# A change to a kernel

A Trainium2 kernel in raw Bass. Each change is traced through the code before it is run; then its result is given, and at the end why.

## The inputs

From the reference program:

~~~python
D_MODEL = 2048
BATCH = 1
SEQ = 256
DEPTH = 1
MLA_HEADS = 8
MLA_Q_RANK = 512
MLA_KV_RANK = 256
MLA_NOPE_DIM = 128
MLA_ROPE_DIM = 64
MLA_QK_DIM = MLA_NOPE_DIM + MLA_ROPE_DIM
MLA_V_DIM = 128
MLA_WIDTH = MLA_HEADS * MLA_V_DIM
ROPE_THETA = 10000.0
Q_BLOCK = 128
NEG_INF = -1e30
GLA_HEADS = 4
GLA_VALUE_DIM = D_MODEL // 2
GLA_KEY_DIM = GLA_VALUE_DIM // 2
GLA_HEAD_K = GLA_KEY_DIM // GLA_HEADS
GLA_HEAD_V = GLA_VALUE_DIM // GLA_HEADS
GLA_GATE_RANK = 16
GLA_GATE_TAU = 16.0
GLA_CHUNK = 64
MIX_WIDTH = MLA_WIDTH + GLA_VALUE_DIM
IN_SPLITS = (MLA_Q_RANK, MLA_KV_RANK, MLA_ROPE_DIM,
             GLA_KEY_DIM, GLA_KEY_DIM, GLA_VALUE_DIM, GLA_GATE_RANK, GLA_VALUE_DIM)
IN_COLS = sum(IN_SPLITS)
D_FF = -(-8 * D_MODEL // (3 * 256)) * 256
N_MOD = 6
RMS_EPS = 1e-6
N_MEM = 256
NSA_HEADS = 16
NSA_GROUPS = 4
NSA_HPG = NSA_HEADS // NSA_GROUPS
HEAD_DIM = 64
NSA_WIDTH = NSA_HEADS * HEAD_DIM
KV_WIDTH = NSA_GROUPS * HEAD_DIM
CMP_LEN = 32
CMP_STRIDE = 16
def setup_inputs(seed=0):
    out = dict(first_inputs(seed))
    for name, value in second_inputs(seed + 1).items():
        if name != "x":
            out[name + "_2"] = value
    return out
def setup_inputs(seed=0):
    import zlib
    import numpy as np
    out = dict(_drawn_inputs(seed))
    spreads = {}
    factors = {'g_pre_mix': 2.747,
     'g_post_mix': 4.431,
     'g_q': 8.0,
     'g_kv': 7.691,
     'g_gla': 15.135,
     'g_pre_ffn': 4.171,
     'g_post_ffn': 18.768,
     'rel_bias_2': 2.868,
     'ln_mix_pre_2': 4.563,
     'ln_mix_post_2': 4.875,
     'ln_x_pre_2': 5.249,
     'ln_x_post_2': 14.878,
     'ln_mem_2': 3.442,
     'ln_ffn_pre_2': 3.566,
     'ln_ffn_post_2': 17.056,
     'cmp_pe_2': 24.174,
     'pool_scale_2': 5.413}
    for name, (base, spread) in spreads.items():
        noise = np.random.default_rng([zlib.crc32(name.encode()), seed]).standard_normal(out[name].shape)
        drawn = base * np.exp(spread * noise) if base else spread * noise
        out[name] = __import__('jax').numpy.asarray(drawn.astype(out[name].dtype))
    for name, factor in factors.items():
        out[name] = (out[name] * factor).astype(out[name].dtype)
    return out
~~~

## The kernel

This version passes the check below. Parts that the changes do not touch are left out, as marked.

~~~python
from contextlib import ExitStack, contextmanager
import numpy as np
import concourse.bass as bass
from concourse import mybir
F32 = mybir.dt.float32
F32R = mybir.dt.float32r
I32 = mybir.dt.int32
U32 = mybir.dt.uint32
ACT = mybir.ActivationFunctionType
ALU = mybir.AluOpType
AX = mybir.AxisListType
P = 128
SEQ, D, RB = 256, 2048, 2
KT = D // P
EPS = 1e-6
NEG = -1e30
MH, QR, KVR, NOPE, ROPE, VD = 8, 512, 256, 128, 64, 128
QKD = NOPE + ROPE
HALF = ROPE // 2
GH, GK, GV, CH = 4, 128, 256, 64
GKEY, GVAL, GR = GH * GK, GH * GV, 16
NCH = SEQ // CH
Z_CQ, Z_CKV, Z_KR = 0, QR, QR + KVR
Z_QG = Z_KR + ROPE
Z_KG = Z_QG + GKEY
Z_VG = Z_KG + GKEY
Z_AG = Z_VG + GVAL
Z_RG = Z_AG + GR
ZW = Z_RG + GVAL
ZCH = [(Z_VG + 640, 400), (Z_QG, GKEY), (Z_KG, GKEY), (Z_VG, 320), (Z_VG + 320, 320), (0, 416), (416, 416), (Z_RG, 512), (Z_RG + 512, 512)]
ZN = len(ZCH)
NH, NG, HD = 16, 4, 64
HPG = NH // NG
KVW = NG * HD
CL, CS, CHID = 32, 16, 128
# ... lines 36 to 52 left out
POOL_BANK = (2, 3, 6, 7)
# ... lines 54 to 58 left out
FN = DFF // 512
FN_ADA = KT // 4
ZK = 3
# ... lines 62 to 70 stand in the diff
TWO_PI_PARTS = (6.28125, 0.0019350051879882812, 3.019916050561733e-07)
MAGIC = 12582912.0
C_ID, C_TRI, C_REV, C_ONE, C_FLIP, C_MASK, C_INVF = 0, 128, 256, 384, 512, 640, 1024
# ... lines 74 to 102 left out
class Slabs:
# ... lines 104 to 120 left out
    def raws(self, ahead=0):
        return self.plus(self.raw + ahead, self.praw)
# ... lines 123 to 126 left out
    def next(self, linear=True):
        self.raw += 1
        self.lin += linear
class Chain:
    def __init__(self, eng, sem):
        self.eng, self.sem, self.n = eng, sem, 0
    def __call__(self, ins):
# ... lines 134 to 140 stand in the diff
GAIN0 = {name: sum(m[1] for m in TURNS[:k] if m[2] == 1) for k, (name, _, _) in enumerate(TURNS)}
HI0 = {name: sum(m[1] * (2 if m[2] == 2 else 1) for m in TURNS[:k]) for k, (name, _, _) in enumerate(TURNS)}
WIDE = {name for name, n, _ in TURNS if n == 8}
LOW = {"cq", "ckv"}
GAINED = {name for name, _, kind in TURNS if kind == 1}
NORMS = ["x", "mem", "cq", "ckv", "o", "f1", "y1", "z2", "mix", "xq", "xo", "f2", "y2"]
POST = ["o", "y1", "mix", "xo", "y2"]
CHUNKS = [("xkv", 2), ("zin", ZN), ("uq", 3), ("uv", 2), ("wout", 4), ("zin2", 2 * Z2N), ("mix", 4), ("xq", 1), ("xo", 4)]
CHUNK0 = {name: sum(n for _, n in CHUNKS[:k]) for k, (name, _) in enumerate(CHUNKS)}
def turn_bank(name, b):
    if name in LOW:
# ... lines 152 to 157 stand in the diff
def build(nc, A, out):
    ctx = ExitStack()
    with ctx:
        named = {}
        def S(name):
            if name not in named:
                named[name] = ctx.enter_context(nc.semaphore(name))
            return named[name]
# ... lines 166 to 170 left out
        def at(name, shape, offset, dt=F32):
            return nc.alloc_sbuf_tensor_at(name, shape, dt, offset=offset)
        raw = sb("raw", [P, 4, 2048])
        wh = sb("wh", [P, 2, 2048], F32R)
        wl = sb("wl", [P, 2, 2048], F32R)
        X = sb("X", [P, RB, D])
        xt0 = base[0]
        XTh = sb("XTh", [P, KT, SEQ], F32R)
        xt1 = base[0]
        XTl = sb("XTl", [P, KT, SEQ], F32R)
        xkT = sb("xkT", [P, XH, SEQ])
        xv = sb("xv", [P, RB, XH * XD])
        zb = base[0]
# ... lines 184 to 187 left out
        CON = sb("CON", [P, CONST_W])
        vT = sb("vT", [P, P])
        bT = sb("bT", [P, P])
        modA = sb("modA", [P, 4, KT])
        gT = sb("gT", [P, KT])
        cT = sb("cT", [P, KT])
        nstat = sb("nstat", [P, len(NORMS), 3, RB])
# ... lines 195 to 206 left out
        Z = at("Z", [P, RB, ZW], zb)
        Z2 = at("Z2", [P, RB, Z2W], zb)
        ROWB = at("ROWB", [P, RB, D], zb)
        MEM = at("MEM", [P, RB, D], xt0)
        XS = at("XS", [P, KT, SEQ], zb + 4 * 4096)
        HROW = at("HROW", [P, RB, 512], zb + 4 * 4096)
        SIL = at("SIL", [P, RB, 512], zb + 4 * 5120)
        JUNK = at("JUNK", [P, D], zb + 4 * 8192)
        TMP = at("TMP", [P, 2, 512], zb + 4 * 10240)
        HTh = at("HTh", [P, 4, SEQ], zb + 4 * 11264, F32R)
        HTl = at("HTl", [P, 4, SEQ], zb + 4 * 12288, F32R)
# ... lines 218 to 223 stand in the diff
        BROW = at("BROW", [P, P], zb + 4 * 13056)
        G = at("G", [P, D], misc)
        XN = at("XN", [P, RB, D], xt1)
        XG = at("XG", [P, KT, SEQ], xt1)
# ... lines 228 to 230 left out
        PB = [ctx.enter_context(nc.psum_tensor(f"bank{b}", [P, 512], F32)) for b in range(8)]
        ident = CON[:, C_ID:C_ID + P]
        tri = CON[:, C_TRI:C_TRI + P]
        rev = CON[:, C_REV:C_REV + P]
        ones = CON[:, C_ONE:C_ONE + P]
        flip = CON[:, C_FLIP:C_FLIP + P]
        mask3 = CON[:, C_MASK:C_MASK + 3 * P]
# ... lines 238 to 260 left out
        qrow = [at(f"qrow{r}", [P, MH, QKD], (xt0, xt1)[r] + 4 * 1536) for r in range(RB)]
        kTn = [at(f"kTn{r}", [P, 4, SEQ], (xt0, xt1)[r] + 4 * 3072) for r in range(2)]
        vrow = at("vrow", [P, RB, MH * VD], misc + 4 * 2048)
        qTs = at("qTs", [P, 2, 512], misc + 4 * 4096)
        krT = at("krT", [ROPE, SEQ], zb + 4 * 11264)
        prob = at("prob", [P, 2, 384], zb + 4 * 11520)
        probT = at("probT", [P, 2, 384], zb + 4 * 12288)
# ... lines 268 to 315 left out
        slab_done, hi_made, slab_used, chunk_out = S("slab_done"), S("hi_made"), S("slab_used"), S("chunk_out")
        landed = [S(f"slab_landed{k}") for k in range(4)]
        @block.sync
        def _(sp):
# ... lines 320 to 332 left out
            def ada(v, k):
                slab(W["w_ada"][:, k, v * D:(v + 1) * D], (D,), False)
            def cols(w, s, c0, width):
                slab(W[w][:, 4 * s:4 * s + 4, c0:c0 + width], (4, width))
# ... lines 337 to 387 left out
            for c in range(3):
                cols("w_uq", 0, 512 * c, 512)
            ada(3, ADA_FIRST)
# ... lines 391 to 402 stand in the diff
                        slab(W["w_ada"][:, bass.ds(st.i * 4 + q, 1), 5 * D:6 * D], (1, D), False)
                def part(w, j):
                    for s in range(4):
                        src = bass.ds(j * 512, 512) if st.i is not None else slice(j * 512, j * 512 + 512)
                        slab(W[w][:, 4 * s:4 * s + 4, src], (4, 512))
                def part_down(j):
                    for n in range(4):
                        src = bass.ds(j * 4, 4) if st.i is not None else slice(j * 4, j * 4 + 4)
# ... lines 411 to 481 left out
            rows = out.rearrange("(r p) n -> p r n", p=P)
# ... lines 483 to 487 left out
        def _(act):
            st = Slabs()
            def f(out_, in_, func, name, **kw):
                act.activation(out_, in_, func, **kw).then_inc(S(name), 1)
            def hi(width=2048):
                act.wait_ge(landed[st.raw % 4], st.landed())
                if st.lin >= 2:
                    act.wait_ge(slab_used, st.lins(-1))
                act.activation(wh[:, st.lin % 2, 0:width], raw[:, st.raw % 4, 0:width], ACT.Copy).then_inc(hi_made, 1)
                st.next()
            def skip(n=1):
                for _ in range(n):
# ... lines 500 to 521 stand in the diff
                act.wait_ge(S("squared"), RB * j + RB)
                f(nstat[:, j, 1, :], nstat[:, j, 0, :], ACT.Sqrt, "rooted", scale=1.0 / D, bias=eps[:, 0:1])
            def norm_rows(name, src, dst, blocks=1):
# ... lines 525 to 528 left out
            def turn_hi(name, dst, k0=0, gain=None, between=None, groups=None):
                for b in groups or range(TURN_N[name]):
                    g = TURN0[name] + b
                    if between and b in (4, 6):
                        between()
                    if gain is not None:
                        act.wait_ge(S("turned"), g + 1)
                        for k in range(2):
                            kt = 2 * b + k
                            f(dst[:, k0 + kt, :], PB[turn_bank(name, b)][:, SEQ * k:SEQ * k + SEQ], ACT.Copy, "turn_hi",
                              scale=gain[:, kt:kt + 1])
                        continue
                    if name in GAINED:
                        act.wait_ge(S("gained"), GAIN0[name] + b + 1)
                        src = TMP[:, g % 2, :] if name != "x" else XS[:, 2 * b:2 * b + 2, :].rearrange("p t n -> p (t n)")
# ... lines 544 to 549 stand in the diff
            def chunk_evac(c, dst, width, scale=1.0, done=None, it=None):
                act.wait_ge(slab_used, done)
                for r in range(RB):
                    act.activation(dst(r), PB[2 * (c % 2) + r][:, 0:width], ACT.Copy, scale=scale(r) if callable(scale) else scale)\
                        .then_inc(chunk_out, 1)
# ... lines 555 to 640 left out
            def gla_squares(h):
                act.wait_ge(S("gla_o"), h + 1)
# ... lines 643 to 649 stand in the diff
                return lambda r: Z[:, r, c0:c0 + n]
            for n in range(ZR):
                hi(4 * ZCH[ZK + n // 4][1])
# ... lines 653 to 670 left out
                    gla_squares(0)
                    gla_squares(1)
# ... lines 673 to 679 stand in the diff
            hi()
            turn_hi("cq", XTh, gain=vT[:, V_GQ:V_GQ + 4])
            z_evac(ZN - 1, st.lin - 1)
            turn_hi("ckv", XTh, 4, gain=vT[:, V_GKV:V_GKV + 2])
            gla_squares(3)
            act.wait_ge(S("gla_sq"), RB * GH)
            f(gst[:, 1, :, :], gst[:, 0, :, :], ACT.Sqrt, "gla_root", scale=1.0 / GV, bias=eps[:, 0:1])
            for c in range(3):
                hi()
                if c:
                    skip()
                chunk_evac(CHUNK0["uq"] + c, lambda r: qrow[r][:, :, :].rearrange("p h d -> p (h d)")[:, 512 * c:512 * c + 512],
                           512, scale=QKD ** -0.5, done=45 + c)
# ... lines 693 to 699 stand in the diff
            for c in range(2):
                act.wait_ge(S("v_made"), c + 1) if c == 0 else act.wait_ge(slab_used, st.lins())
# ... lines 702 to 716 stand in the diff
                    for r in range(RB):
                        part = prob[:, g % 2, P * r:P * (2 * r + 1)]
                        f(part, part, ACT.Exp, "exped", bias=mst[:, g % 4, 0, r:r + 1], accum_out=mst[:, g % 4, 1, r:r + 1])
                g = h - 2
                if 0 <= g < MH:
# ... lines 722 to 759 stand in the diff
            chunk_left("o")
            act.wait_ge(S("rel_row"), 2)
            act.dma_start(rel_d, relrow[:, :].unsqueeze(1).broadcast_to([NH, P, REL_W])).then_inc(S("rel_out"), 16)
            def ffn(k, pre, after, more, gain=None):
                if k == 0:
                    j = NORMS.index(pre)
                    for r in range(RB):
                        for c in range(4):
# ... lines 768 to 770 left out
                            f(JUNK[:, 512 * c:512 * c + 512], X[:, r, 512 * c:512 * c + 512], ACT.Square, "x_sq",
                              accum_out=xsq[:, r, c:c + 1])
# ... lines 773 to 782 left out
                def chunk(j):
                    for _ in range(0 if isinstance(j, int) and j == 0 else 3):
                        hi()
                    skip(st.praw == 16)
                    hi()
                    hi()
                    act.wait_ge(slab_used, st.lins(-2))
                    if not isinstance(j, int) or k or j:
                        act.wait_ge(S("h_made"), j * RB + b0)
                    for r in range(RB):
                        act.activation(SIL[:, r, :], PB[r][:, :], ACT.Silu,
                                       scale=nstat[:, NORMS.index(pre), 2, r:r + 1] if k else 1.0).then_inc(S("silu_out"), 1)
                    if not isinstance(j, int) or j:
                        hidden_hi(j - 1, HTh)
                    for _ in range(2):
                        hi()
# ... lines 799 to 997 left out
        def _(pe):
            st = Slabs()
            def turn(name, src, ready, groups=None, after=None):
                ready()
                for b in groups or range(TURN_N[name]):
                    g = TURN0[name] + b
                    if name == "y":
                        pe.wait_ge(S("merged"), 3 * RB * (3 if b < 6 else 4))
# ... lines 1006 to 1019 stand in the diff
                                              src(r, 2 * b + k), ident)
                    mm.then_inc(S("turned"), 1)
            def turn_into(name, src, ready, first_slab, after=None):
                turn(name, src, ready, range(4), after)
                for s in range(4):
                    pe.wait_ge(S("turn_free"), TURN0[name] + 2 * s + 2)
# ... lines 1026 to 1028 left out
            def turned_ready(name):
                pe.wait_ge(S("turn_free"), TURN0[name] + TURN_N[name])
            def slab_mm(banks, kts, width, first, last, lhs=None, half=False, row_free=None):
                hi_t, lo_t = lhs or (XTh, XTl)
                pe.wait_ge(slab_done, st.raws(1))
                n = len(kts)
                w = [t[:, st.lin % 2, 0:n * width].rearrange("p (t n) -> p t n", t=n) for t in (wh, wl)]
                for r in range(RB):
                    if row_free is not None:
                        pe.wait_ge(chunk_out, row_free + r + 1)
                    for q, k in enumerate(kts):
                        rows = slice(P * r, P * r + P)
# ... lines 1041 to 1048 left out
            def chunk(c, kts, width, skip=(0, 0, 0, 0), free=None, turning=None, ready=None):
                if free is not None:
                    pe.wait_ge(chunk_out, free)
                elif c >= 2:
                    pe.wait_ge(chunk_out, RB * (c - 1))
                n = len(kts) // 4
                def part(s):
                    if ready:
                        ready(s)
                    slab_mm((2 * (c % 2), 2 * (c % 2) + 1), kts[4 * s:4 * s + 4], width, s == 0, s == n - 1)
                    for _ in range(skip[s]):
                        st.next(False)
                if turning:
                    turn_into(*turning[:3], part, *turning[3:])
                else:
                    for s in range(n):
                        part(s)
            ALL = list(range(KT))
# ... lines 1067 to 1074 stand in the diff
                    if b >= len(banks):
                        pe.wait_ge(S("g_out"), gain_rows.n + b - 1)
                    for k in range(4):
                        mm = pe.matmul(PB[banks[b % len(banks)]][:, P * k:P * k + P],
                                       gT[:, 4 * b + k:4 * b + k + 1].broadcast_to([P, P]), ident, start=True, stop=True)
                    mm.then_inc(S("g_wide"), 1)
# ... lines 1081 to 1084 left out
            pe.transpose(PB[0][:, 0:126], VROW[0:126, :], ident[0:126, 0:126]).then_inc(S("vec_turned"), 1)
            pe.transpose(PB[1][:, 0:P], BROW[:, :], ident).then_inc(S("vec_turned"), 1)
            pe.wait_ge(S("rel_bias_in"), 32)
            pe.transpose(PB[2][0:BUCKETS, 0:NH], rb16[:, :], ident[0:NH, 0:NH]).then_inc(S("rel_turned"), 1)
# ... lines 1089 to 1255 left out
            for b in range(4):
                for k in range(2):
                    h = 2 * b + k
                    o = PB[4 + b][:, SEQ * k:SEQ * k + SEQ]
                    for t in range(2):
                        cols = slice(NOPE * h, NOPE * h + NOPE)
# ... lines 1262 to 1264 left out
                mm.then_inc(S("kT_made") if b < 3 else slab_used, 1)
            st.next()
            st.next(False)
            pe.wait_ge(slab_done, st.raws(1))
            w = [t[:, st.lin % 2, :].rearrange("p (t n) -> p t n", t=2) for t in (wh, wl)]
            for c in range(2):
                n = CHUNK0["uv"] + c
                pe.wait_ge(chunk_out, RB * (n - 1))
                for r in range(RB):
                    o, rows = PB[2 * (n % 2) + r][:, :], slice(P * r, P * r + P)
                    for t in range(2):
                        cols = slice(512 * c, 512 * c + 512)
                        pe.matmul(o, XTh[:, 4 + t, rows], w[0][:, t, cols], start=t == 0, stop=False)
                        pe.matmul(o, XTh[:, 4 + t, rows], w[1][:, t, cols], start=False, stop=False)
# ... lines 1279 to 1309 stand in the diff
                    mm.then_inc(S("scored"), 1)
# ... lines 1311 to 1340 stand in the diff
            mod_sum(4)
            def ffn(k, pre):
                b0 = RB * FN * k
                y0 = 8 * (FN + 1) * k
                def gate_up(j, half):
                    if isinstance(j, int) and j == 0:
                        if half == 0:
                            rows = X if k else ROWB
# ... lines 1349 to 1640 left out
            turn("xo", lambda r, k: SIL[:, r, P * k:P * k + P], lambda: pe.wait_ge(S("xatt_o"), RB * XH))
# ... lines 1642 to 1646 left out
        def _(dve):
            st = Slabs()
            link = Chain(dve, S("dve_step"))
            def tt(out_, a, b, op):
                return dve.tensor_tensor(out_, a, b, op)
            def lo(width=2048):
                dve.wait_ge(hi_made, st.lins(1))
# ... lines 1654 to 1676 stand in the diff
                    link(tt(mtmp[:, :], PB[7][:, 0:KT], bT[:, KT * v:KT * v + KT], ALU.add))
                    dve.scalar_tensor_tensor(modA[:, 3, :], mtmp[:, :], 1.0, gain, ALU.add, ALU.mult)\
                        .then_inc(S("mod_ready"), 1)
                else:
                    gain = bT[:, 96:112] if v == 2 else bT[:, 112:128]
                    link(tt(mtmp[:, :], PB[7][:, 0:KT], bT[:, KT * v:KT * v + KT], ALU.add))
                    tt(gT[:, :], mtmp[:, :], gain, ALU.mult).then_inc(S("mod_ready"), 1)
            def norm_inv(name):
                j = NORMS.index(name)
                dve.wait_ge(S("rooted"), j + 1)
                dve.reciprocal(nstat[:, j, 2, :], nstat[:, j, 1, :]).then_inc(S("rooted_inv"), 1)
            def turn_lo(name, hi_t, lo_t, gain=None, shift=None, k0=0, between=None, groups=None):
                n = TURN_N[name]
                def gained(b):
# ... lines 1691 to 1694 left out
                    for k in range(2):
                        kt = 2 * b + k
                        half = slice(SEQ * k, SEQ * k + SEQ)
                        ins = dve.tensor_scalar(TMP[:, g % 2, half], PB[turn_bank(name, b)][:, half], gain[:, kt:kt + 1],
# ... lines 1699 to 1734 left out
            def weigh(name, c):
                m = 4 * RB * POST.index(name) + RB * c
                for r in range(RB):
                    dve.wait_ge(S("part_sq"), m + r + 1)
                    y = ROWB[:, r, 512 * c:512 * c + 512]
                    tt(y, y, G[:, 512 * c:512 * c + 512], ALU.mult).then_inc(S("weighed"), 1)
# ... lines 1741 to 1750 left out
                dve.tensor_reduce(nstat[:, j, 0, :], psq[:, q, :, :], AX.X, ALU.add).then_inc(S("squared"), RB)
# ... lines 1752 to 1908 left out
            for n in range(ZR):
# ... lines 1910 to 1927 left out
                    state_steps(1)
                if n == 20:
# ... lines 1930 to 1940 stand in the diff
            lo()
            r_gained(1)
# ... lines 1943 to 1945 left out
            for h in range(GH):
                for r in range(RB):
                    v, g = Z_VG + GV * h, Z_RG + GV * h
# ... lines 1949 to 1957 stand in the diff
                    cos = cs[:, r, 0:1, :].broadcast_to([P, n, HALF])
                    sin = cs[:, r, 1:2, :].broadcast_to([P, n, HALF])
# ... lines 1960 to 1965 left out
                    tt(x1, t[0], t[1], ALU.subtract).then_inc(S("roped_half"), 1)
                    tt(x2, t[2], t[3], ALU.add).then_inc(S("roped"), 1)
                    dve.wait_ge(S("roped"), RB * (1 - part) + r + 1)
            dve.wait_ge(S("sines"), 1)
            roped(1)
# ... lines 1971 to 1984 stand in the diff
                                          negate=True).then_inc(S("maxed"), 1)
                h = t - 3
                if 0 <= h < MH:
# ... lines 1988 to 2011 stand in the diff
            for c in range(4):
                x_add(j, 0, c)
            x_add(j, 1, 0)
            dve.wait_ge(S("x_sq"), 4)
            dve.tensor_reduce(nstat[:, n, 0, 0:1], xsq[:, 0, :], AX.X, ALU.add).then_inc(S("squared"), 1)
# ... lines 2017 to 2020 left out
            dve.reciprocal(nstat[:, n, 2, 0:1], nstat[:, n, 1, 0:1]).then_inc(S("row_inv"), 1)
# ... lines 2022 to 2026 left out
            dve.tensor_reduce(nstat[:, n, 0, 1:2], xsq[:, 1, :], AX.X, ALU.add).then_inc(S("squared"), 1)
# ... lines 2028 to 2030 left out
            for c in range(4):
                cols = slice(512 * c, 512 * c + 512)
# ... lines 2033 to 2357 left out
~~~

## The check

Each version is built for the chip and then run in the instruction-level simulator with its race detector on. The run must end, and the outputs must be finite and agree with the reference within bounds. A version can fail by a data race, a semaphore race, a deadlock, NaN or inf, wrong values, a read of memory that it has not written, or a refusal by the build. The simulator fills memory that was never written with NaN and refuses most reads of bytes that still belong to an earlier tile.

## Change 1, to the kernel above

~~~diff
--- before.py
+++ after.py
@@ -62,9 +62,16 @@
 ZR = 4 * (ZN - ZK)
 AHEAD = ((0, 1), (2,), (3, 4))
 ADA_SHIFT = (1, 2, 3) + tuple(range(5, 18))
-ADA_NEXT = {ZR - 4: 2, ZR - 3: 2, ZR - 2: 2, ZR - 1: 1}
+ADA_NEXT = {ZR - 6: 1, ZR - 5: 1, ZR - 4: 2, ZR - 3: 1, ZR - 2: 2, ZR - 1: 1}
 next_row = {n: sum(ADA_NEXT[m] for m in ADA_NEXT if m < n) for n in ADA_NEXT}
 ADA_FIRST = sum(ADA_NEXT.values())
+ATT_ADA = range(1, KT - ADA_FIRST - 1)
+FILL = ((0, 2), (0, 3), (1, 2), (1, 3))
+FILL_LO = (2, 4, 6)
+FILL_ROWS = (0, 2, 2, 2)
+SCALE0, OUT0 = 7, 8
+OUT_SLABS = [(0, 0), (1, 0), (0, 1), (1, 1)] + [(c, s) for c in (2, 3) for s in (2, 3, 0, 1)]
+ROWS_AFTER = (0, 2, 1, 2, 1, 2, 1, 2, 1, 2, 1, 0)
 XKV = [(i // 4, i % 4) for i in range(8)]
 BUCKETS, MAXD = 32, 2048
 REL_W = SEQ + P
@@ -134,7 +141,7 @@
         self.n += 1
         ins.then_inc(self.sem, 1)
         self.eng.wait_ge(self.sem, self.n)
-TURNS = [("mem", 8, 2), ("x", 8, 1), ("cq", 2, 2), ("ckv", 1, 2), ("o", 8, 0), ("f1", 8, 1), ("z2", 8, 2),
+TURNS = [("mem", 8, 2), ("x", 8, 1), ("cq", 2, 2), ("ckv", 1, 2), ("og", 4, 0), ("o", 4, 0), ("f1", 8, 1), ("z2", 8, 2),
          ("att", 4, 0), ("y", 8, 0), ("xq", 8, 2), ("xo", 2, 0), ("f2", 8, 2)]
 TURN_N = {name: n for name, n, _ in TURNS}
 TURN0 = {name: sum(m[1] for m in TURNS[:k]) for k, (name, _, _) in enumerate(TURNS)}
@@ -152,6 +159,8 @@
         return 2 + (TURN0[name] + b) % 2
     if name == "y":
         return (0, 1, 2, 3, 2, 3, 4, 5)[b]
+    if name in ("og", "o"):
+        return 4 + b
     return 4 + (b % 4 if name in WIDE else (TURN0[name] + b) % 2)
 def added(name, chunk=3, blocks=RB):
     return 4 * RB * POST.index(name) + RB * chunk + blocks
@@ -218,6 +227,10 @@
         H2h = at("H2h", [P, 4, SEQ], zb + 4 * 6144, F32R)
         H2l = at("H2l", [P, 4, SEQ], zb + 4 * 7168, F32R)
         ACC = at("ACC", [P, D], zb + 4 * 13408)
+        ACC2 = at("ACC2", [P, D], zb + 4 * 9216)
+        JUNK2 = at("JUNK2", [P, 1024], zb + 4 * 11264)
+        GT2h = at("GT2h", [P, 4, SEQ], zb + 4 * 8192, F32R)
+        GT2l = at("GT2l", [P, 4, SEQ], zb + 4 * 6816, F32R)
         wgu = at("wgu", [GR + 1, GKEY], zb + 4 * 11264)
         aT = at("aT", [GR + 1, SEQ], zb + 4 * 12288)
         VROW = at("VROW", [P, P], zb + 4 * 12928)
@@ -391,12 +404,22 @@
             slab(W["w_uk"], (2, 1024))
             ada(3, ADA_FIRST + 1)
             slab(W["w_uv"], (2, 1024))
-            for k in range(ADA_FIRST + 2, KT):
-                ada(3, k)
-            for c in range(4):
-                for s in range(4):
+            for t in range(MH + 1):
+                if t in (0,) + FILL_LO:
+                    if t in ATT_ADA:
+                        ada(3, ADA_FIRST + 1 + t)
+                    c, s = FILL[((0,) + FILL_LO).index(t)]
                     cols("w_out", s, 512 * c, 512)
-                    ada(4, 4 * c + s)
+                elif t in ATT_ADA:
+                    ada(3, ADA_FIRST + 1 + t)
+                if t == SCALE0:
+                    ada(4, 0)
+            k = 1
+            for (c, s), rows in zip(OUT_SLABS, ROWS_AFTER):
+                cols("w_out", s, 512 * c, 512)
+                for _ in range(rows):
+                    ada(4, k)
+                    k += 1
             def ffn(gate, up, down, extra):
                 def ada_row(q):
                     if extra and st.i is not None and st.praw == 16:
@@ -500,22 +523,23 @@
                     st.next(False)
             def root_table():
                 act.activation(rooted[:, :], eps[:, :], ACT.Sqrt)
-            def norm_stats(name, src, n, ready=None, junk=0):
+            def norm_stats(name, src, n, ready=None, junk=JUNK):
                 j = NORMS.index(name)
                 for r in range(RB):
                     if ready is not None:
                         act.wait_ge(S("x_added"), added(ready, blocks=r + 1))
                     act.wait_ge(S("squared"), RB * j + r) if j + r else None
-                    f(JUNK[:, junk:junk + n], src(r), ACT.Square, "squared", accum_out=nstat[:, j, 0, r:r + 1])
+                    f(junk[:, 0:n], src(r), ACT.Square, "squared", accum_out=nstat[:, j, 0, r:r + 1])
                 act.wait_ge(S("squared"), RB * j + RB)
                 f(nstat[:, j, 1, :], nstat[:, j, 0, :], ACT.Sqrt, "rooted", scale=1.0 / n, bias=eps[:, 0:1])
             def post_square(name, c, ready=None):
                 m = 4 * RB * POST.index(name) + RB * c
+                junk = ACC2 if name == "o" else JUNK
                 for r in range(RB):
                     ready(r)
                     if m + r >= 4:
                         act.wait_ge(S("part_sq"), m + r - 3)
-                    f(JUNK[:, 512 * ((m + r) % 4):512 * ((m + r) % 4) + 512], ROWB[:, r, 512 * c:512 * c + 512], ACT.Square,
+                    f(junk[:, 512 * ((m + r) % 4):512 * ((m + r) % 4) + 512], ROWB[:, r, 512 * c:512 * c + 512], ACT.Square,
                       "part_sq", accum_out=psq[:, POST.index(name), r, c:c + 1])
             def post_root(name):
                 j = NORMS.index(name)
@@ -544,6 +568,8 @@
                     else:
                         act.wait_ge(S("turned"), g + 1)
                         src = PB[turn_bank(name, b)][:, :]
+                    if name == "og" and b == 2:
+                        act.wait_ge(S("roped"), 2 * RB)
                     f(dst[:, k0 + 2 * b:k0 + 2 * b + 2, :].rearrange("p t n -> p (t n)"), src, ACT.Copy, "turn_hi")
                 if between:
                     between()
@@ -643,7 +669,7 @@
                 for r in range(RB):
                     if h + r:
                         act.wait_ge(S("gla_sq"), RB * h + r)
-                    f(JUNK[:, 1024:1024 + GV], PB[4 + h][:, GV * r:GV * r + GV], ACT.Square, "gla_sq",
+                    f(JUNK2[:, 0:GV], PB[4 + h][:, GV * r:GV * r + GV], ACT.Square, "gla_sq",
                       accum_out=gst[:, 0, h, r:r + 1])
             def latent(name):
                 c0, n = {"cq": (Z_CQ, QR), "ckv": (Z_CKV, KVR)}[name]
@@ -673,7 +699,7 @@
                 if n == 18:
                     gla_squares(2)
                     for name, width in (("cq", QR), ("ckv", KVR)):
-                        norm_stats(name, latent(name), width, junk=1536)
+                        norm_stats(name, latent(name), width, junk=JUNK2[:, 512:1024])
                 if n == 20:
                     for name in ("cq", "ckv"):
                         norm_rows(name, latent(name), latent(name), RB)
@@ -693,7 +719,6 @@
             for b in range(4):
                 if b == 1:
                     hi()
-                    skip()
                 act.wait_ge(S("kT_made"), b + 1) if b < 3 else act.wait_ge(slab_used, st.lins(-1))
                 f(kTn[b // 2][:, 2 * (b % 2):2 * (b % 2) + 2, :].rearrange("p h n -> p (h n)"),
                   PB[(4, 5, 6, 7)[b]][:, :], ACT.Copy, "kT_out")
@@ -702,15 +727,18 @@
                 for r in range(RB):
                     act.activation(vrow[:, r, 512 * c:512 * c + 512], PB[2 * ((CHUNK0["uv"] + c) % 2) + r][:, :],
                                    ACT.Copy).then_inc(chunk_out, 1)
+            hi()
+            turn_hi("og", XTh, groups=(0, 1))
             act.wait_ge(S("kr_turned"), 1)
-            f(krT[:, :], PB[4][0:ROPE, 0:SEQ], ACT.Copy, "kr_out")
+            f(krT[:, :], PB[3][0:ROPE, 0:SEQ], ACT.Copy, "kr_out")
+            turn_hi("og", GT2h, -4, groups=(2, 3))
             for h in range(MH + 2):
                 if h < MH:
                     act.wait_ge(S("q_turned"), h + 1)
                     if h >= 2:
                         act.wait_ge(S("scored"), h - 1)
-                    f(qTs[:, h % 2, 0:SEQ], PB[4 + h % 2][:, 0:SEQ], ACT.Copy, "q_out")
-                    f(qTs[0:ROPE, h % 2, SEQ:2 * SEQ], PB[4 + h % 2][0:ROPE, SEQ:2 * SEQ], ACT.Copy, "q_out")
+                    f(qTs[:, h % 2, 0:SEQ], PB[4][:, 0:SEQ], ACT.Copy, "q_out")
+                    f(qTs[0:ROPE, h % 2, SEQ:2 * SEQ], PB[4][0:ROPE, SEQ:2 * SEQ], ACT.Copy, "q_out")
                 g = h - 1
                 if 0 <= g < MH:
                     act.wait_ge(S("maxed"), RB * (g + 1))
@@ -722,38 +750,49 @@
                     act.wait_ge(S("p_turned"), g + 1)
                     if g >= 2:
                         act.wait_ge(S("pv_done"), g - 1)
-                    f(probT[:, g % 2, :], PB[2 + g % 2][:, 0:3 * P], ACT.Copy, "pT_out")
-            skip(KT - ADA_FIRST - 3)
-            hi()
-            def ada_hi():
-                skip()
-                hi()
+                    f(probT[:, g % 2, :], PB[6][:, 0:3 * P], ACT.Copy, "pT_out")
+                skip(h in ATT_ADA)
+                if h in FILL_LO:
+                    hi()
+                if h == SCALE0:
+                    skip()
+                if h == OUT0:
+                    out0 = st.lin
+                    hi()
             def chunk_squared(name, layer, c, done):
                 chunk_evac(CHUNK0[layer] + c, lambda r: ROWB[:, r, 512 * c:512 * c + 512], 512, done=done)
                 post_square(name, c, lambda r: act.wait_ge(chunk_out, RB * (CHUNK0[layer] + c) + r + 1))
             def last_squared(name, layer, done):
                 m, c = 4 * RB * POST.index(name) + RB * 3, CHUNK0[layer] + 3
+                junk = ACC2 if name == "o" else JUNK
                 act.wait_ge(slab_used, done)
                 for r in range(RB):
                     act.wait_ge(S("part_sq"), m + r - 3)
                     if r:
                         act.wait_ge(S("weighed"), m + 1)
-                    f(JUNK[:, 512 * ((m + r) % 4):512 * ((m + r) % 4) + 512], PB[2 * (c % 2) + r][:, :], ACT.Square,
+                    f(junk[:, 512 * ((m + r) % 4):512 * ((m + r) % 4) + 512], PB[2 * (c % 2) + r][:, :], ACT.Square,
                       "part_sq", accum_out=psq[:, POST.index(name), r, 3:4])
             def chunk_left(name):
                 act.wait_ge(S("weighed"), 4 * RB * (POST.index(name) + 1))
                 act.activation(rooted[:, :], eps[:, :], ACT.Copy).then_inc(chunk_out, RB)
-            turn_hi("o", XTh, between=ada_hi)
-            for c in range(4):
-                for s in range(4):
-                    if c or s == 3:
-                        ada_hi()
-                    if c and s == 0:
-                        chunk_squared("o", "wout", c - 1, st.lin - 2)
-                    if (c, s) == (1, 1):
-                        for b in range(4):
-                            act.wait_ge(S("g_wide"), b + 1)
-                            f(G[:, 512 * b:512 * b + 512], PB[4 + b][:, :], ACT.Copy, "g_out")
+            turn_hi("o", XTh, 4, groups=(0, 1, 2))
+            hi()
+            turn_hi("o", XTh, 4, groups=(3,))
+            skip(ROWS_AFTER[1])
+            for n in range(2, 12):
+                hi()
+                skip(ROWS_AFTER[n])
+                if n == 4:
+                    act.wait_ge(S("mod_sum"), 10)
+                    chunk_squared("o", "wout", 0, out0 + 3)
+                if n == 5:
+                    chunk_squared("o", "wout", 1, out0 + 4)
+                    for b in range(4):
+                        act.wait_ge(S("g_wide"), b + 1)
+                        f(G[:, 512 * b:512 * b + 512], PB[4 + b][:, :], ACT.Copy, "g_out")
+                if n == 9:
+                    chunk_squared("o", "wout", 2, out0 + 8)
+            hi()
             root_table()
             last_squared("o", "wout", st.lin - 1)
             post_root("o")
@@ -1006,14 +1045,20 @@
                         pe.wait_ge(S("turn_free"), TURN0[name] + (b - 1 if b in (4, 5) else 0))
                     elif name in WIDE:
                         pe.wait_ge(S("turn_free"), TURN0[name] + max(0, b - 3))
+                    elif name in ("og", "o"):
+                        pe.wait_ge(S("turn_free"), TURN0[name])
                     elif g >= 2:
                         pe.wait_ge(S("turn_free"), g - 1)
                     if after:
                         pe.wait_ge(S("x_added"), added(after, b // 2))
                     if name == "f1":
                         pe.wait_ge(S("normed"), RB * 3 + 1 + b // 2 + 1)
-                    if name == "o" and b == 3:
-                        pe.wait_ge(S("mod_ready"), 10)
+                    if name == "og" and b == 0:
+                        pe.wait_ge(S("kT_out"), 4)
+                    if name == "o":
+                        pe.wait_ge(S("mla_o"), RB * (2 * b + 2))
+                    if name == "o" and b == 1:
+                        pe.wait_ge(S("masked"), MH)
                     for k in range(2):
                         for r in range(RB):
                             mm = pe.transpose(PB[turn_bank(name, b)][:, SEQ * k + P * r:SEQ * k + P * r + P],
@@ -1067,8 +1112,9 @@
             def mod_sum(v):
                 pe.wait_ge(slab_done, st.raws())
                 pe.wait_ge(S("mod_ready"), v + 6)
+                bank, acc = (PB[4], ACC2) if v == 3 else (PB[7], ACC)
                 for k in range(KT):
-                    mm = pe.matmul(PB[7][:, k:k + 1], ACC[:, P * k:P * k + P], ones[:, 0:1], start=True, stop=True)
+                    mm = pe.matmul(bank[:, k:k + 1], acc[:, P * k:P * k + P], ones[:, 0:1], start=True, stop=True)
                 mm.then_inc(S("mod_sum"), 1)
             def gain_rows(banks):
                 for b in range(4):
@@ -1279,31 +1325,61 @@
                         mm = pe.matmul(o, XTl[:, 4 + t, rows], w[0][:, t, cols], start=False, stop=t == 1)
                 mm.then_inc(S("v_made") if c == 0 else slab_used, 1)
             st.next()
-            st.next(False)
+            og = lambda r, k: Z[:, r, Z_VG + P * k:Z_VG + P * k + P]
+            turn("og", og, lambda: None, (0, 1))
+            pe.wait_ge(S("roped"), RB)
+            pe.wait_ge(chunk_out, RB * CHUNK0["wout"])
+            for r in range(RB):
+                mm = pe.transpose(PB[3][0:ROPE, P * r:P * r + P], Z[:, r, Z_KR:Z_QG], ident)
+            mm.then_inc(S("kr_turned"), 1)
+            turn("og", og, lambda: None, (2, 3))
             pe.wait_ge(S("roped"), 2 * RB)
-            pe.wait_ge(S("kT_out"), 4)
-            for r in range(RB):
-                mm = pe.transpose(PB[4][0:ROPE, P * r:P * r + P], Z[:, r, Z_KR:Z_QG], ident)
-            mm.then_inc(S("kr_turned"), 1)
             pe.wait_ge(S("kr_out"), 1)
-            pe.wait_ge(chunk_out, RB * CHUNK0["wout"])
+            mla_row = lambda r, k: Z[:, r, Z_QG + P * k:Z_QG + P * k + P]
+            def out_slab(c, s, rows=range(RB)):
+                if rows[0] == 0:
+                    pe.wait_ge(slab_done, st.raws(1))
+                hi_t, lo_t = (GT2h, GT2l) if s == 3 else (XTh, XTl)
+                k0 = (4, 8, 0, 0)[s]
+                w = [t[:, st.lin % 2, :].rearrange("p (t n) -> p t n", t=4) for t in (wh, wl)]
+                for r in rows:
+                    o, rows_r = PB[2 * ((CHUNK0["wout"] + c) % 2) + r][:, :], slice(P * r, P * r + P)
+                    for q in range(4):
+                        pe.matmul(o, hi_t[:, k0 + q, rows_r], w[0][:, q, :], start=s == 2 and q == 0, stop=False)
+                        pe.matmul(o, hi_t[:, k0 + q, rows_r], w[1][:, q, :], start=False, stop=False)
+                        mm = pe.matmul(o, lo_t[:, k0 + q, rows_r], w[0][:, q, :], start=False, stop=s == 1 and q == 3)
+                if rows[-1] == RB - 1:
+                    mm.then_inc(slab_used, 1)
+                    st.next()
+            def fill(half):
+                k = half // 2
+                if half % 2 == 0:
+                    for _ in range(FILL_ROWS[k]):
+                        st.next(False)
+                if half == 0:
+                    pe.wait_ge(S("turn_free"), TURN0["og"] + TURN_N["og"])
+                out_slab(*FILL[k], rows=range(half % 2, half % 2 + 1))
             for t in range(MH + 3):
                 if t < MH:
-                    if t >= 2:
-                        pe.wait_ge(S("q_out"), 2 * (t - 1))
+                    if t == 0:
+                        pe.wait_ge(S("turn_free"), TURN0["og"] + 1)
+                    else:
+                        pe.wait_ge(S("q_out"), 2 * t)
                     for r in range(RB):
-                        pe.transpose(PB[4 + t % 2][:, P * r:P * r + P], qrow[r][:, t, 0:NOPE], ident)
-                        mm = pe.transpose(PB[4 + t % 2][0:ROPE, SEQ + P * r:SEQ + P * r + P], qrow[r][:, t, NOPE:QKD],
+                        pe.transpose(PB[4][:, P * r:P * r + P], qrow[r][:, t, 0:NOPE], ident)
+                        mm = pe.transpose(PB[4][0:ROPE, SEQ + P * r:SEQ + P * r + P], qrow[r][:, t, NOPE:QKD],
                                           ident)
                     mm.then_inc(S("q_turned"), 1)
                 h = t - 1
                 if 0 <= h < MH:
                     pe.wait_ge(S("q_out"), 2 * (h + 1))
-                    if h >= 2:
-                        pe.wait_ge(S("masked"), h - 1)
+                    if h == 0:
+                        pe.wait_ge(S("turn_free"), TURN0["og"] + TURN_N["og"])
+                    else:
+                        pe.wait_ge(S("masked"), h)
                     for r in range(RB):
                         nk = P * (r + 1)
-                        o = PB[6 + h % 2][:, P * r:P * r + nk]
+                        o = PB[5][:, P * r:P * r + nk]
                         pe.matmul(o, qTs[:, h % 2, P * r:P * r + P], kTn[h // 4][:, h % 4, 0:nk], start=True, stop=False)
                         mm = pe.matmul(o, qTs[0:ROPE, h % 2, SEQ + P * r:SEQ + P * r + P], krT[:, 0:nk], start=False,
                                        stop=True)
@@ -1311,30 +1387,40 @@
                 h = t - 2
                 if 0 <= h < MH:
                     pe.wait_ge(S("exped"), RB * (h + 1))
-                    if h >= 2:
-                        pe.wait_ge(S("pT_out"), h - 1)
+                    if h:
+                        pe.wait_ge(S("pT_out"), h)
                     for b in range(3):
-                        mm = pe.transpose(PB[2 + h % 2][:, P * b:P * b + P], prob[:, h % 2, P * b:P * b + P], ident)
+                        mm = pe.transpose(PB[6][:, P * b:P * b + P], prob[:, h % 2, P * b:P * b + P], ident)
                     mm.then_inc(S("p_turned"), 1)
                 h = t - 3
                 if 0 <= h < MH:
                     pe.wait_ge(S("pT_out"), h + 1)
-                    if h >= 2:
-                        pe.wait_ge(S("mla_o"), RB * (h - 1))
+                    if h:
+                        pe.wait_ge(S("mla_o"), RB * h)
                     v = [vrow[:, r, VD * h:VD * h + VD] for r in range(RB)]
-                    o = PB[h % 2]
+                    o = PB[7]
                     pe.matmul(o[:, 0:VD], probT[:, h % 2, 0:P], v[0], start=True, stop=True)
                     pe.matmul(o[:, P:P + VD], probT[:, h % 2, P:2 * P], v[0], start=True, stop=False)
                     mm = pe.matmul(o[:, P:P + VD], probT[:, h % 2, 2 * P:3 * P], v[1], start=False, stop=True)
                     mm.then_inc(S("pv_done"), 1)
-            for _ in range(KT - ADA_FIRST - 3):
-                st.next(False)
-            pe.wait_ge(S("masked"), MH)
-            mod_sum(3)
-            for c in range(4):
-                chunk(CHUNK0["wout"] + c, ALL, 512, skip=(1, 1, 1, 1), turning=None if c else (
-                    "o", lambda r, k: Z[:, r, Z_QG + P * k:Z_QG + P * k + P], lambda: pe.wait_ge(S("mla_o"), RB * MH)))
-                if c == 0:
+                if 1 <= t <= 8:
+                    fill(t - 1)
+                if t == MH + 1:
+                    turn("o", mla_row, lambda: None, (0, 1))
+            turn("o", mla_row, lambda: None, (2,))
+            st.next(False)
+            for n, (c, s) in enumerate(OUT_SLABS):
+                if n in (0, 2):
+                    pe.wait_ge(S("turn_free"), TURN0["o"] + n + 2)
+                if n in (4, 8):
+                    pe.wait_ge(chunk_out, RB * (CHUNK0["wout"] + n // 4))
+                out_slab(c, s)
+                for _ in range(ROWS_AFTER[n]):
+                    st.next(False)
+                if n == 0:
+                    mod_sum(3)
+                    turn("o", mla_row, lambda: None, (3,))
+                if n == 3:
                     pe.wait_ge(S("mod_ready"), 10)
                     gain_rows((4, 5, 6, 7))
             pe.wait_ge(S("g_out"), 4)
@@ -1654,23 +1740,23 @@
                 tt(wl[:, st.lin % 2, 0:width], raw[:, st.raw % 4, 0:width], f32(wh[:, st.lin % 2, 0:width]),
                    ALU.subtract).then_inc(slab_done, 1)
                 st.next()
-            def ada(k, k0=None):
+            def ada(k, k0=None, acc=ACC):
                 dve.wait_ge(landed[st.raw % 4], st.landed())
                 if st.raw or st.i is not None:
                     dve.wait_ge(slab_done, st.raws())
                 w = raw[:, st.raw % 4, :]
                 if k0 is not None:
-                    ins = dve.scalar_tensor_tensor(ACC[:, :], w, cT[:, bass.ds(k0 + k, 1)], ACC[:, :], ALU.mult, ALU.add)
+                    ins = dve.scalar_tensor_tensor(acc[:, :], w, cT[:, bass.ds(k0 + k, 1)], acc[:, :], ALU.mult, ALU.add)
                 elif k == 0:
-                    ins = dve.tensor_scalar(ACC[:, :], w, cT[:, 0:1], None, ALU.mult)
+                    ins = dve.tensor_scalar(acc[:, :], w, cT[:, 0:1], None, ALU.mult)
                 else:
-                    ins = dve.scalar_tensor_tensor(ACC[:, :], w, cT[:, k:k + 1], ACC[:, :], ALU.mult, ALU.add)
+                    ins = dve.scalar_tensor_tensor(acc[:, :], w, cT[:, k:k + 1], acc[:, :], ALU.mult, ALU.add)
                 ins.then_inc(slab_done, 1)
                 st.next(False)
             def mod_fin(v):
                 dve.wait_ge(S("mod_sum"), v + 7)
                 if v == 3:
-                    tt(modA[:, 2, :], PB[7][:, 0:KT], bT[:, KT * v:KT * v + KT], ALU.add)\
+                    tt(modA[:, 2, :], PB[4][:, 0:KT], bT[:, KT * v:KT * v + KT], ALU.add)\
                         .then_inc(S("mod_ready"), 1)
                 elif v == 4:
                     gain = vT[:, V_PRE_FFN:V_PRE_FFN + KT]
@@ -1930,11 +2016,10 @@
                     norm_inv("cq")
                     norm_inv("ckv")
                     mod_fin(2)
-                    dve.wait_ge(S("mod_ready"), 9)
                 if n in ADA_SHIFT:
                     ada(ADA_SHIFT.index(n))
                 for k in range(ADA_NEXT.get(n, 0)):
-                    ada(next_row[n] + k)
+                    ada(next_row[n] + k, acc=ACC2)
             lo()
             turn_lo("cq", XTh, XTl, gain=vT[:, V_GQ:V_GQ + 4])
             turn_lo("ckv", XTh, XTl, gain=vT[:, V_GKV:V_GKV + 2], k0=4)
@@ -1949,9 +2034,9 @@
                     dve.scalar_tensor_tensor(Z[:, r, v:v + GV], PB[4 + h][:, GV * r:GV * r + GV], gst[:, 2, h, r:r + 1],
                                              Z[:, r, g:g + GV], ALU.mult, ALU.mult).then_inc(S("gla_done"), 1)
             lo()
-            ada(ADA_FIRST)
+            ada(ADA_FIRST, acc=ACC2)
             lo()
-            ada(ADA_FIRST + 1)
+            ada(ADA_FIRST + 1, acc=ACC2)
             def roped(part):
                 for r in range(RB):
                     x, n = ((qrow[r][:, :, NOPE:QKD], MH), (Z[:, r, Z_KR:Z_QG].rearrange("p (h d) -> p h d", h=1), 1))[part]
@@ -1971,14 +2056,16 @@
             lo()
             dve.wait_ge(chunk_out, RB * CHUNK0["uv"])
             roped(0)
-            ada(ADA_FIRST + 2)
+            lo()
+            turn_lo("og", XTh, XTl, groups=(0, 1))
+            turn_lo("og", GT2h, GT2l, k0=-4, groups=(2, 3))
             for t in range(MH + 3):
                 h = t - 1
                 if 0 <= h < MH:
                     dve.wait_ge(S("scored"), h + 1)
                     if h >= 2:
                         dve.wait_ge(S("p_turned"), h - 1)
-                    tt(prob[:, h % 2, :], PB[6 + h % 2][:, 0:3 * P], mask3, ALU.add).then_inc(S("masked"), 1)
+                    tt(prob[:, h % 2, :], PB[5][:, 0:3 * P], mask3, ALU.add).then_inc(S("masked"), 1)
                     dve.wait_ge(S("masked"), h + 1)
                     for r in range(RB):
                         dve.tensor_reduce(mst[:, h % 4, 0, r:r + 1], prob[:, h % 2, P * r:P * (2 * r + 1)], AX.X, ALU.max,
@@ -1988,24 +2075,35 @@
                     dve.wait_ge(S("pv_done"), h + 1)
                     link(dve.reciprocal(mst[:, h % 4, 2, :], mst[:, h % 4, 1, :]))
                     for r in range(RB):
-                        dve.tensor_scalar(Z[:, r, Z_QG + VD * h:Z_QG + VD * h + VD], PB[h % 2][:, P * r:P * r + VD],
+                        dve.tensor_scalar(Z[:, r, Z_QG + VD * h:Z_QG + VD * h + VD], PB[7][:, P * r:P * r + VD],
                                           mst[:, h % 4, 2, r:r + 1], None, ALU.mult).then_inc(S("mla_o"), 1)
-                if 1 <= t <= KT - ADA_FIRST - 3:
-                    ada(ADA_FIRST + 2 + t)
+                if t in ATT_ADA:
+                    ada(ADA_FIRST + 1 + t, acc=ACC2)
+                if t in FILL_LO:
+                    lo()
+                if t == SCALE0:
+                    ada(0)
+                if t == OUT0:
+                    lo()
+                if t == MH + 1:
+                    turn_lo("o", XTh, XTl, k0=4, groups=(0, 1))
+            lo()
+            turn_lo("o", XTh, XTl, k0=4, groups=(2,))
+            scale_f = iter(range(1, KT))
+            def rows_after(n):
+                for _ in range(ROWS_AFTER[n]):
+                    ada(next(scale_f))
+            ada(next(scale_f))
             mod_fin(3)
+            turn_lo("o", XTh, XTl, k0=4, groups=(3,))
+            ada(next(scale_f))
+            for n in range(2, 12):
+                lo()
+                rows_after(n)
+                if n in (6, 7, 11):
+                    dve.wait_ge(S("g_out"), 4)
+                    weigh("o", (6, 7, 11).index(n))
             lo()
-            scale_f = iter(range(KT))
-            def ada_lo():
-                ada(next(scale_f))
-                lo()
-            turn_lo("o", XTh, XTl, between=ada_lo)
-            for c in range(4):
-                for s in range(4):
-                    if c or s == 3:
-                        ada_lo()
-                    if c and s == 2:
-                        dve.wait_ge(S("g_out"), 4)
-                        weigh("o", c - 1)
             weigh_last("o", "wout", st.lin - 1)
             add_normed("o", True)
             j, n = NORMS.index("o"), NORMS.index("f1")
~~~

### Trace

1. The diff, in order.
- Constants: `ADA_NEXT` gains n=18 and 19; new schedules `ATT_ADA`, `FILL`, `OUT_SLABS`, `ROWS_AFTER`.
- `TURNS`: "o" (8) becomes "og" (4) and "o" (4), on banks 4+b.
- Buffers in floats from `zb`: `ACC2` 9216..11264, `JUNK2` 11264..12288, `GT2h` 8192..9216, `GT2l` 6816..7840.
- SP: slab order rewritten.
- ACT: junk targets, og/o splits, bank 3 for kr, bank 4 for q, bank 6 for probT, new hi/skip order.
- PE: `mod_sum(3)` in bank 4 from `ACC2`, `out_slab`, `fill`, attention on banks 4 to 7.
- DVE: `acc=` argument, one `mod_ready` wait removed, new lo/ada order, `weigh` moved.

2. Row counts. ZR = 24. `ADA_NEXT` is {18:1, 19:1, 20:2, 21:1, 22:2, 23:1}, sum 8, so `ADA_FIRST` = 8. Rows 8 and 9 surround w_uk. `ATT_ADA` is range(1, 7) and gives rows 10 to 15. All 16 rows of v=3 are present. For v=4, row 0 is at t=7, and `ROWS_AFTER` sums to 15. Complete.

3. Do four queues agree on slab order? SP emits uv, f0, rows t1 and t2, f1, rows t3 and t4, f2, rows t5 and t6, f3, scale row 0, then out n=0, n=1, two rows, n=2, one row, and so on. ACT drops the skip after uv, does `hi()` for f0, `skip(h in ATT_ADA)` before hi at 2, 4, 6, skip at 7, hi at 8. DVE has the same: ada, then lo, `ada(0)` at 7, lo at 8. PE uses `FILL_ROWS` (0,2,2,2), then one `st.next(False)`, then `ROWS_AFTER`. After n=1, DVE does one ada before and one after `mod_fin(3)`, two in all. They agree. How the z phase's PE code advances over rows at n=18 and 19 is left out.

4. Weight slots. hi f1 (h=2) needs uv used; hi f2 (h=4) needs f0 used, PE t=2; hi f3 (h=6) needs f1 used, t=4; hi out0 (h=8) needs f2 used, t=6. PE reads f1 at t=3 after DVE lo at t=2, f2 at 5 after 4, f3 at 7 after 6. Each dependency points to an earlier trip.

5. Does the single-buffered attention lock? PE t waits `q_out` 2t, head t-1. ACT trip t-1 starts with that copy, after trip t-2, which needs `maxed` 2(t-2) and `p_turned` t-3; PE supplied both inputs by trip t-2. PE's `mla_o` RB*(t-3) comes from DVE trip t-1, which needs `scored` t-1, `p_turned` t-3 and `pv_done` t-3 before it. At t=10, `mla_o` 14 comes from DVE t=9 before its `turn_lo`. That `turn_lo` needs PE's o turn 0,1 at the end of t=9, which needs `mla_o` 8. No cycle.

6. PSUM reuse. Bank 4: og b0 freed by `turn_free` TURN0+1; each q by `q_out`; o b0 after the `q_out` 16 wait at t=8; `mod_sum(3)` after `TURN0["o"]+2`. Bank 5: og by TURN_N, then `masked` h, then `masked` MH for o b1. Bank 6: `pT_out` h, and `pT_out` 8 was waited for before o b2. Bank 7: `mla_o` RB*h, then 16 for o b3. `gain_rows` follows n=2's wait for `turn_free`+4 and `mod_ready` 10. Bank 3 for kr waits `chunk_out` 32, the v evacuation, and fill (1,2) follows `kr_out`. These are all bank-wide guards.

7. Accumulation. `CHUNK0["wout"]` = 16, so c=0 and 2 use banks 0,1 and c=1 and 3 use 2,3. Every chunk starts with s=2, q=0, and ends with s=1, q=3. Other groups in between are in other banks, so the `first_mm` zero region described in the Trainium skill's PSUM page does not clear them. `k0` = (4,8,0,0): s=0 reads XT 4..7 (mla 0 to 3), s=1 reads 8..11, s=2 reads og 0..3, s=3 reads `GT2`. With k0=-4, og b=2,3 land at 0..3. Indices are correct.

8. Do the new XT writes hit live data? XTh kts 6..11 are floats 1536..3072, which is `qrow0`; XTl likewise holds `qrow1`. Their last reader is PE t=7, and o b1 is turned at t=9, before ACT and DVE write. kTn starts at 3072, just past kt 11. og writes kts 0..3, whose cq readers precede uk and uv. Closed by program order through `turned`.

9. `GT2l`: 6816-3920 = 2896 = `Z_RG` of row 1, ending at 7840. Those gates are consumed by DVE's `gla_done` products before DVE writes `GT2l`. og sources (5776..6800 in row 1) lie below it. PE's og read follows uv's `slab_done`, an increment later than `gla_done` on the FIFO DVE. `GT2h`: ACT has `act.wait_ge(S("roped"), 2 * RB)` before b==2, so a rope scratch there would be covered.

10. `JUNK2` 0..255 overlays `wgu` (11264..11776). Gates must be formed before `gla_o`, for which `gla_squares` waits. `krT` is written later by ACT after the `gla_sq` wait; `prob` is written after DVE has passed the cq and ckv roots. The norm junk fits: 512 floats at 11776..12288.

11. `ACC2` overlaps TMP (10240..11264) and JUNK's upper half. The gla and latent junk has moved away. Does `turn_lo("cq")` write TMP between rows 7 and 8? cq is kind 2; `GAINED` holds only kind 1, and `turn_hi` with gain reads PSUM directly, twice per group. The TMP write printed sits in `gained(b)`, counted by `GAIN0` for kind 1 only. The lo branch for cq is left out; the counts indicate that it does not use TMP. The rope scratch address is also left out, but the wait in step 9 points to 8192..9216, where 4 x 256 floats just fit.

12. `ACC2` as junk for "o": ACT waits `mod_sum` 10 at n==4, after PE has read it. `mod_sum(3)` itself waits `slab_done` past row 15 and `mod_ready` 9. Removing DVE's wait for 9 is harmless: the rows go to `ACC2`, `mod_fin(3)` does not use `mtmp`, and PE still waits 9. `ada(0)` overwrites ACC after `mod_fin(2)` waited `mod_sum` 9.

13. Output tail. Chunk 0 is complete at out0+3 (n=0 and 2 finish it), chunk 1 at out0+4, chunk 2 at out0+8, chunk 3 at out0+12. ACT has 13 hi's, so `st.lin - 1` = out0+12. PE n=4 waits 34, met at ACT n==4; n=8 waits 36, met at n==5. DVE at n=6 waits `g_out` 4, from ACT n==5, whose `g_wide` follows PE n=3. DVE n=11 waits chunk 2's squares, from ACT n==9. No cycle. ROWB ends at 4096, its Z sources have all been turned by then, and `GT2l` is above.

14. Crossing at n=0: `mod_fin(3)` precedes DVE `turn_lo` o b3, and PE issues `mod_sum(3)` before that turn. ACT does hi n=1 before `turn_hi` (3), and DVE's lo n=1 needs only this hi. Orders match.

15. Weighing. No printed line breaks. The riskiest access is `ACC2` over TMP and the old junk from n=18; it closes through the `JUNK2` move and the kind-1-only TMP path, with the cq branch and rope scratch unseen. The second risk is the unseen z-phase counting. The forecast is a pass.

Verdict before the run: it passes the check (chance of passing: 79 in 100).

### Result

The version passed the check.

## Why change 1 passed

A near version deadlocked:

~~~text
DeadlockException: Deadlock detected!
simulate(): machine quiescent with 41 timeline(s) still parked — deadlock:
  core 0 I-11372: parked on SemWait { wait: SyncWait { sync_type: semaphore, id: 100, ant_name: Some("slab_done"), wait_mode: sem_ge_imm, wait_value: Some(529), wait_reg: None }, receive_overhead_ns: 29 }
  core 0 I-11
~~~

From that version to this one:

~~~diff
--- before.py
+++ after.py
@@ -68,5 +68,5 @@
 ATT_ADA = range(1, KT - ADA_FIRST - 1)
 FILL = ((0, 2), (0, 3), (1, 2), (1, 3))
-FILL_HI, FILL_LO = (1, 4, 6), (2, 4, 6)
+FILL_LO = (2, 4, 6)
 FILL_ROWS = (0, 2, 2, 2)
 SCALE0, OUT0 = 7, 8
@@ -720,5 +720,4 @@
                 if b == 1:
                     hi()
-                    skip()
                 act.wait_ge(S("kT_made"), b + 1) if b < 3 else act.wait_ge(slab_used, st.lins(-1))
                 f(kTn[b // 2][:, 2 * (b % 2):2 * (b % 2) + 2, :].rearrange("p h n -> p (h n)"),
@@ -754,8 +753,6 @@
                     f(probT[:, g % 2, :], PB[6][:, 0:3 * P], ACT.Copy, "pT_out")
                 skip(h in ATT_ADA)
-                if h in FILL_HI:
-                    skip(h + 1 in ATT_ADA and FILL_LO[FILL_HI.index(h)] == h + 1)
+                if h in FILL_LO:
                     hi()
-                    skip(-1 * 0)
                 if h == SCALE0:
                     skip()
~~~

The easiest place to break was the raw-slab count that each queue keeps separately, and it rests on ACT.

After `slab(W["w_uv"], (2, 1024))`, SP now sends the first `w_out` slab with no row between. ACT must therefore do `hi()` at `b == 1` with no `skip()`. Afterwards it skips once per row in `skip(h in ATT_ADA)`, six in all, with `hi()` at trips 2, 4 and 6. This matches SP and DVE.

The near version kept the old `skip()`, which had stood for the row once sent there. At h = 1 it also skipped for the row of trip 2, and at h = 2 `skip(h in ATT_ADA)` counted that row again. That makes 8 skips for 6 rows. ACT is one slab ahead at the first two fills and two ahead from the third on. `skip(-1 * 0)` does nothing.

From there `hi` waits for and converts the wrong raw slots. Two slabs too far, it likely ends at a `landed` value that SP cannot supply. `hi_made` then stops, DVE's `lo` stops, and `slab_done` stays below 529. The message gives only that wait, not its engine, so the exact closing point is not pinned. The rule comes from the code: every queue's `Slabs` count must follow SP's order.

On a chip. No chip run of this version is shown, and a pass in the simulator leaves that open.

The trace in hindsight. The forecast was right. Step 3 decided it by comparing the four orders, including the missing skip after uv; step 4 closed the weight slots. Steps 9 and 11 rested partly on left-out lines: the rope scratch address was inferred, and so was the claim that the cq branch does not use TMP. Step 3 left the z-phase PE advance open. The pass settles these doubts for the simulator only. Step 1 omitted that n = 21 fell from two rows to one; step 2 has the right value and the sum of 8.

To carry over. When a change moves slabs in a stream that several queues count separately, list the new order and recount every queue's conversions and skips against it, including old skips that stood for moved rows and any row counted both early and in its own trip.
